# A change to a kernel

A Trainium2 kernel in raw Bass. Each change is traced through the code before it is run; then its result is given, and at the end why.

## The inputs

From the reference program:

~~~python
D_MODEL = 2048
BATCH = 1
SEQ = 256
DEPTH = 2
N_HEADS = 16
HEAD_DIM = D_MODEL // N_HEADS
BRANCH = N_HEADS * HEAD_DIM
PLE_DIM = 256
ROPE_THETA = 10000.0
SB_Q_BLOCK = 128
MOBA_BLOCK = 256
MOBA_TOPK = 3
MOBA_Q_CHUNK = 64
N_A = DEPTH // 2
N_B = DEPTH - N_A
DEEPNORM_ALPHA = (2.0 * DEPTH) ** 0.25
DEEPNORM_BETA = (8.0 * DEPTH) ** -0.25
LN_EPS = 1e-5
NEG_BIG = -1e30
kernel_name = 'yoco_stickbreak_moba_hybrid'
_drawn_inputs = setup_inputs
def setup_inputs(seed: int = 0) -> dict:
    key = jax.random.key(seed)
    ks = jax.random.split(key, 13)
    f32 = jnp.float32
    def nrm(k, shape, scale):
        return jax.random.normal(k, shape, f32) * scale
    return {
        'x': nrm(ks[0], (BATCH, SEQ, D_MODEL), 1.0),
        'p': nrm(ks[1], (DEPTH, BATCH, SEQ, PLE_DIM), 1.0),
        'w_in_a': nrm(ks[2], (N_A, D_MODEL, 4 * BRANCH), D_MODEL ** -0.5),
        'w_out_a': nrm(ks[3], (N_A, BRANCH, D_MODEL), BRANCH ** -0.5 * DEEPNORM_BETA),
        'w_kv': nrm(ks[4], (D_MODEL, 2 * BRANCH), D_MODEL ** -0.5),
        'ln_kv_g': 1.0 + nrm(ks[5], (D_MODEL,), 0.02),
        'ln_kv_b': nrm(ks[6], (D_MODEL,), 0.02),
        'w_in_b': nrm(ks[7], (N_B, D_MODEL, 2 * BRANCH), D_MODEL ** -0.5),
        'w_out_b': nrm(ks[8], (N_B, BRANCH, D_MODEL), BRANCH ** -0.5 * DEEPNORM_BETA),
        'ln_g': 1.0 + nrm(ks[9], (DEPTH, D_MODEL), 0.02),
        'ln_b': nrm(ks[10], (DEPTH, D_MODEL), 0.02),
        'w_ple': nrm(ks[11], (DEPTH, PLE_DIM, D_MODEL), PLE_DIM ** -0.5),
        'w_ple_gate': nrm(ks[12], (DEPTH, D_MODEL, D_MODEL), D_MODEL ** -0.5),
    }
def setup_inputs(seed=0):
    import zlib
    import numpy as np
    out = dict(_drawn_inputs(seed))
    spreads = {}
    factors = {'ln_kv_g': 8.0, 'ln_kv_b': 8.0}
    for name, (base, spread) in spreads.items():
        noise = np.random.default_rng([zlib.crc32(name.encode()), seed]).standard_normal(out[name].shape)
        drawn = base * np.exp(spread * noise) if base else spread * noise
        out[name] = jnp.asarray(drawn.astype(out[name].dtype))
    for name, factor in factors.items():
        out[name] = (out[name] * factor).astype(out[name].dtype)
    return out
~~~

## The kernel

This version passes the check below. Parts that the changes do not touch are left out, as marked.

~~~python
import math
from contextlib import ExitStack
import concourse.bass as bass
import numpy as np
from concourse import mybir
F32 = mybir.dt.float32
F32R = mybir.dt.float32r
BF16 = mybir.dt.bfloat16
ALU = mybir.AluOpType
ACT = mybir.ActivationFunctionType
AX = mybir.AxisListType
P = 128
NEG = -1e30
LN_EPS = 1e-5
COLS = 512
# ... lines 16 to 19 left out
def build(nc, xt, x, pt, w_in_a, w_out_a, w_kv, w_in_b, w_out_b, w_ple, w_ple_gate,
          ln_rows, ln_cols, rope, out):
    D, T = xt.shape
    TT = T // P
    KT = D // P
    DH = P
    HG = COLS // DH
    G = D // COLS
# ... lines 28 to 33 left out
    assert TT == 2 and PC == SPLITS and LAYERS == 2 and HG == 4 and G == 4
# ... lines 35 to 62 left out
    with ExitStack() as ctx:
        def sb(name, shape, dt=F32):
            return ctx.enter_context(nc.sbuf_tensor(name, [P, *shape], dt))
        def sem(name):
            return ctx.enter_context(nc.semaphore(name))
# ... lines 68 to 70 left out
        act0 = sb("act0", [2, KT, T], F32R)
# ... lines 72 to 75 left out
        q_parts = nc.alloc_sbuf_tensor_at("q_parts", [P, 2, HG, T], F32R, offset=big1_at)
        k_parts = nc.alloc_sbuf_tensor_at("k_parts", [P, 2, HG, P], F32R, offset=big1_at + 4 * 2 * HG * T)
        sp_parts = nc.alloc_sbuf_tensor_at("sp_parts", [P, 2, 2, 2, SC], F32R, offset=big1_at)
        w_parts = nc.alloc_sbuf_tensor_at("w_parts", [P, 2, 2, 2, T], F32R, offset=big1_at)
        heads = sb("heads", [3 * HG * T + 2 * 2 * SC])
# ... lines 81 to 84 left out
        stage = sb("stage", [HG * T])
        q1_parts = nc.alloc_sbuf_tensor_at("q1_parts", [P, 2, HG, P], F32R, offset=stage_at)
# ... lines 87 to 94 left out
        ln_col = sb("ln_col", [3, 2, KT])
# ... lines 96 to 104 left out
        aux = ctx.enter_context(nc.psum_tensor("aux", [P, 4 * COLS], F32))
        x2_spill = nc.dram_tensor("x2_spill", [T, D], F32).ap()
        tokens = "p (t n) -> p t n"
        qn, kn, vn_a, zn_a = (big0[:, i * TT * COLS:(i + 1) * TT * COLS].rearrange(tokens, t=TT)
                              for i in range(4))
        q_all = big0[:, :].rearrange("p (h t) -> p h t", t=T)
        sz_all = big1[:, :].rearrange("p (h t) -> p h t", t=T)
        x_raw = big1[:, :].rearrange("p (k t) -> p k t", t=T)
        res = [big1[:, :].rearrange(tokens, t=TT), big0[:, :].rearrange(tokens, t=TT)]
        ple = [big0[:, :].rearrange(tokens, t=TT), big1[:, :].rearrange(tokens, t=TT)]
        HT = HG * T
        kT = heads[:, 0:HT].rearrange("p (h t) -> p h t", t=T)
        qT = heads[:, HT:2 * HT].rearrange("p (h t) -> p h t", t=T)
        prob = heads[:, 2 * HT:2 * HT + 4 * SC].rearrange("p (b h c) -> p b h c", b=2, c=SC)
        gt = heads[:, 2 * HT + 4 * SC:].rearrange("p (h t) -> p h t", t=T)
        gain = heads[:, 0:D]
        offset = heads[:, D:2 * D]
        rope_tmp = heads[:, 0:HT].rearrange("p (t h d) -> p t h d", t=TT, d=DH)
        roped_out = heads[:, 2 * HT:3 * HT].rearrange("p (t h d) -> p t h d", t=TT, d=DH)
        roped_rows = heads[:, 2 * HT:3 * HT].rearrange(tokens, t=TT)
        stage_kt = stage[:, :].rearrange("p (k t) -> p k t", t=T)
        stage_tn = stage[:, :].rearrange(tokens, t=TT)
        p_raw = stage[:, 0:PIECE_K * T].rearrange("p (k t) -> p k t", t=T)
        neg_upper_raw, neg_ones_raw = stage[:, 0:P], stage[:, P:2 * P]
        k1_parts = act1[:, :, KT - HG:KT, :]
        w1_parts = k1_parts.rearrange("p s (b h) t -> p s b h t", b=2)
        p_act = act0[:, :, KT - PIECE_K:KT, :]
        aux_b = aux[:, :].rearrange("p (b n) -> p b n", n=COLS)
        aux_kt = [aux[:, 0:HT].rearrange("p (k t) -> p k t", t=T),
                  aux[:, HT:2 * HT].rearrange("p (k t) -> p k t", t=T)]
        def acc_of(parity):
            if isinstance(parity, int):
                return acc[:, parity * 2 * COLS:(parity + 1) * 2 * COLS].rearrange(tokens, t=TT)
            return acc[:, bass.ts(parity, 2 * COLS)].rearrange(tokens, t=TT)
        def quarter(ap, c):
            return ap[:, HG * c:HG * c + HG] if isinstance(c, int) else ap[:, bass.ds(c * HG, HG)]
        def columns(ap, c):
            return ap[:, :, COLS * c:COLS * c + COLS] if isinstance(c, int) else ap[:, :, bass.ts(c, COLS)]
        def scores_of(b):
            return aux_b[:, 2 * b:2 * b + 2, 0:SC]
        w_landed = [sem(f"dma_w_landed{i}") for i in range(RAWS)]
        x_landed = [sem(f"dma_x_landed{i}") for i in range(PC)]
        tables_landed = sem("dma_tables_landed")
        res_landed = [sem(f"dma_res_landed{i}") for i in range(G)]
        p_landed = sem("dma_p_landed")
        ln_rows_landed = sem("dma_ln_rows_landed")
        x2_spilled = sem("dma_x2_spilled")
        out_stored = sem("dma_out_stored")
        consts_done = sem("pool_consts_done")
        rstd_done = sem("pool_rstd_done")
        gained = sem("pool_gained")
        x1_ready = sem("pool_x1_ready")
        q_group_ready = sem("pool_q_group_ready")
        masks_done = sem("act_masks_done")
        hi_ready = sem("act_hi_ready")
        act_hi = sem("act_operand_hi")
        p_hi = sem("act_p_hi")
        qT_ready = sem("act_qT_ready")
        kT_ready = sem("act_kT_ready")
        abs_done = sem("act_abs_done")
        exp_done = sem("act_exp_done")
        ln_done = sem("act_ln_done")
        probs_raw = sem("act_probs_raw")
        w_ready = sem("act_w_ready")
        sp_hi = sem("act_sp_hi")
        q_hi = sem("act_q_hi")
        k_hi = sem("act_k_hi")
        v_hi = sem("act_v_hi")
        weights_hi = sem("act_weights_hi")
        sz_ready = sem("act_sz_ready")
        ple_evac = sem("act_ple_evac")
        sig_ready = sem("act_sig_ready")
        normed_1 = sem("act_normed_1")
        lo_ready = sem("dve_lo_ready")
        act_ready = sem("dve_operand_ready")
        p_ready = sem("dve_p_ready")
        chunk_evac = sem("dve_chunk_evac")
        tile_0_added = sem("dve_tile_0_added")
        masked = sem("dve_masked")
        sp_raw = sem("dve_sp_raw")
        sp_ready = sem("dve_sp_ready")
        sp_lo = sem("dve_sp_lo")
        q_lo = sem("dve_q_lo")
        k_lo = sem("dve_k_lo")
        v_lo = sem("dve_v_lo")
        weights_lo = sem("dve_weights_lo")
        gated = sem("dve_gated")
        rope_mul = sem("dve_rope_mul")
        roped = sem("dve_roped")
        neg_max_ready = sem("dve_neg_max_ready")
        inv_ready = sem("dve_inv_ready")
        probs_ready = sem("dve_probs_ready")
        stats_done = sem("dve_stats_done")
        moments_done = sem("dve_moments_done")
        var_done = sem("dve_var_done")
        shift_done = sem("dve_shift_done")
        normed_0 = sem("dve_normed_0")
        full_ready = sem("dve_full_ready")
        x2_sum = sem("dve_x2_sum")
        x2_ready = sem("dve_x2_ready")
        piece_used = sem("pe_piece_used")
        tile_0_done = sem("pe_tile_0_done")
        qT_psum = sem("pe_qT_psum")
        kT_psum = sem("pe_kT_psum")
        scores_ready = sem("pe_scores_ready")
        cum_ready = sem("pe_cum_ready")
        probsT_psum = sem("pe_probsT_psum")
        pv_done = sem("pe_pv_done")
        zT_psum = sem("pe_zT_psum")
        lnT_psum = sem("pe_lnT_psum")
        x2T_psum = sem("pe_x2T_psum")
        block = ctx.enter_context(nc.Block())
        @block.sync
        def _(sp):
            def load(n, r, matrix, j, c):
                rows = matrix[j * PIECE_K * P:(j + 1) * PIECE_K * P, :]
                cols = rows[:, c * COLS:(c + 1) * COLS] if isinstance(c, int) else rows[:, bass.ts(c, COLS)]
                if not isinstance(n, int) or n >= RAWS:
                    sp.wait_ge(lo_ready, n - RAWS + 1)
                sp.dma_start(raw[:, r % RAWS], cols.rearrange("(k p) n -> p k n", p=P)) \
                    .then_inc(w_landed[r % RAWS], 16)
            def load_chunk(n, base, matrix, c):
                for j in range(PC):
                    load(n + j, (base + j) % SPLITS, matrix, j, c)
            wa = w_in_a[0]
            for j in range(PC):
                sp.dma_start(x_raw[:, PIECE_K * j:PIECE_K * (j + 1), :],
                             xt[j * PIECE_K * P:(j + 1) * PIECE_K * P, :].rearrange("(k p) t -> p k t", p=P)) \
                    .then_inc(x_landed[j], 16)
                load(j, j, wa, j, 0)
            load_chunk(PC, 0, wa, G)
            with sp.Fori(0, G - 1) as g:
                n = g * (4 * PC) + 2 * PC
                load_chunk(n, 0, wa, g + 2 * G)
                load_chunk(n + PC, 0, wa, g + 3 * G)
                load_chunk(n + 2 * PC, 0, wa, g + 1)
                load_chunk(n + 3 * PC, 0, wa, g + 1 + G)
            load_chunk(N_OUT[0] - 2 * PC, 0, wa, 3 * G - 1)
            load_chunk(N_OUT[0] - PC, 0, wa, 4 * G - 1)
            def load_out_ple_gate(layer, w_out):
                n = N_OUT[layer]
                for i, (c, j) in enumerate(OUT_ORDER):
                    load(n + i, (n + i) % SPLITS, w_out, j, c)
                for c in range(G):
                    load(N_PLE[layer] + c, (N_PLE[layer] + c) % SPLITS, w_ple[layer], 0, c)
                with sp.Fori(0, G) as c:
                    load_chunk(c * PC + N_GATE[layer], N_GATE[layer], w_ple_gate[layer], c)
            load_out_ple_gate(0, w_out_a[0])
            with sp.Fori(0, 2 * G) as c:
                load_chunk(c * PC + N_Q, N_Q, w_in_b[0], c)
            with sp.Fori(0, G) as g:
# ... lines 256 to 269 left out
        def _(pool):
# ... lines 271 to 297 left out
            def gain_and_offset(layer):
                pool.wait_ge(ln_rows_landed, 32 * (layer + 1))
                for c in range(G):
                    x1 = columns(res[layer], c)
                    row = lambda r: r[:, c * COLS:(c + 1) * COLS].unsqueeze(1).broadcast_to((P, TT, COLS))
                    pool.wait_ge(lnT_psum, (2 * G if layer else 0) + c + 1)
# ... lines 304 to 311 left out
            pool.dma_start(ln_col[:, :, :, :], ln_cols).then_inc(tables_landed, 16)
# ... lines 313 to 338 left out
        def _(act):
# ... lines 340 to 352 left out
            def operand_hi(dst, src, c):
                nc.scalar.activation(quarter(dst[:, 0], c), src, ACT.Copy).then_inc(act_hi, 1)
            def copy_qT(k, dst):
                act.wait_ge(qT_psum, k + 1)
                nc.scalar.activation(dst, aux_kt[0], ACT.Copy, scale=SCALE).then_inc(qT_ready, 1)
            def q_copies(k):
                act.wait_ge(qT_psum, k + 1)
                nc.scalar.activation(qT[:, :, P:T], aux_kt[0][:, :, P:T], ACT.Copy, scale=SCALE).then_inc(qT_ready, 1)
                nc.scalar.activation(q_parts[:, 0], aux_kt[0], ACT.Copy, scale=SCALE).then_inc(q_hi, 1)
            def k_copies(k):
                act.wait_ge(kT_psum, k + 1)
                nc.scalar.activation(kT[:, :, P:T], aux_kt[1][:, :, P:T], ACT.Copy).then_inc(kT_ready, 1)
                nc.scalar.activation(k_parts[:, 0], aux_kt[1][:, :, 0:P], ACT.Copy).then_inc(k_hi, 1)
# ... lines 366 to 372 left out
            def k_copies_b(k):
                act.wait_ge(kT_psum, k + 1)
                nc.scalar.activation(kT[:, :, 0:P], aux_kt[1][:, :, 0:P], ACT.Copy).then_inc(kT_ready, 1)
                nc.scalar.activation(k1_parts[:, 0], aux_kt[1], ACT.Copy).then_inc(k_hi, 1)
# ... lines 377 to 382 left out
            def exp_abs(k, b):
# ... lines 384 to 386 left out
                nc.scalar.activation(prob[:, b], prob[:, b], ACT.Exp, scale=-1.0).then_inc(exp_done, 1)
            def log_1p(k):
                for b in range(2):
                    act.wait_ge(exp_done, k * 2 + (b + 1))
                    nc.scalar.activation(prob[:, b], prob[:, b], ACT.Ln, bias=1.0).then_inc(ln_done, 1)
# ... lines 392 to 406 left out
            def softmax_exp(k, b):
                act.wait_ge(neg_max_ready, (k - G) * 2 + (b + 1))
                for t in range(TT):
                    for h in range(2):
                        lo, hi = (0, P) if t == 0 else (P, SC)
                        i = 2 * t + h
                        last = nc.scalar.activation(prob[:, b, h, lo:hi], aux_b[:, 2 * b + h, lo:hi], ACT.Exp,
                                                    bias=neg_max[:, b, i:i + 1],
                                                    accum_out=row_sum[:, b, i:i + 1])
                last.then_inc(probs_raw, 1)
            def probsT_copies(k, b):
                act.wait_ge(probsT_psum, (k - G) * 2 + (b + 1))
                s = scores_of(b)
                nc.scalar.activation(prob[:, b, :, T:SC], s[:, :, T:SC], ACT.Copy).then_inc(w_ready, 1)
                nc.scalar.activation(w1_parts[:, 0, b], s[:, :, 0:T], ACT.Copy).then_inc(weights_hi, 1)
            for j in range(PC):
                act.wait_ge(x_landed[j], 16)
                part = slice(PIECE_K * j, PIECE_K * (j + 1))
                nc.scalar.activation(act0[:, 0, part], x_raw[:, part], ACT.Copy).then_inc(act_hi, 1)
                split(j, j)
            act.wait_ge(consts_done, 12)
            nc.scalar.activation(neg_upper[:, :], neg_upper_raw, ACT.Copy)
            nc.scalar.activation(neg_ones[:, :], neg_ones_raw, ACT.Copy).then_inc(masks_done, 1)
            def after_k(k):
                return {4: [lambda: q_copies(k)]}
            def after_v(k):
                return {2: [lambda: k_copies(k)], 4: [lambda: exp_abs(k, 0)],
                        5: [lambda: exp_abs(k, 1), lambda: log_1p(k)],
                        6: [lambda: softplus_hi(k, 0)], 7: [lambda: softplus_hi(k, 1), lambda: values_hi(k)]}
            def after_z(k):
                return {3: [lambda: stick_weights(k, 0)],
                        4: [lambda: stick_weights(k, 1), lambda: stick_weights_hi(k, 0)],
                        5: [lambda: stick_weights_hi(k, 1)]}
            def gate_group(k):
                return {2: [lambda: silu_z_group(k)], 3: [lambda: gated_hi(k, k)]}
            pieces(0, 0)
            pieces(PC, 0, after_k(0))
            with act.Fori(0, G - 1) as g:
                n = g * (4 * PC) + 2 * PC
                pieces(n, 0, after_v(g))
                pieces(n + PC, 0, after_z(g))
                pieces(n + 2 * PC, 0, gate_group(g))
                pieces(n + 3 * PC, 0, after_k(g + 1))
            pieces(N_OUT[0] - 2 * PC, 0, after_v(G - 1))
            pieces(N_OUT[0] - PC, 0, after_z(G - 1))
            def split_p(layer):
                act.wait_ge(p_landed, 16 * (layer + 1))
                act.wait_ge(piece_used, N_OUT[layer])
                nc.scalar.activation(p_act[:, 0], p_raw, ACT.Copy).then_inc(p_hi, 1)
            def ple_out(layer, c):
                act.wait_ge(piece_used, N_PLE[layer] + c + 1)
                src = (aux if c < 2 else acc)[:, (c % 2) * 2 * COLS:(c % 2 + 1) * 2 * COLS]
                nc.scalar.activation(columns(ple[layer], c), src.rearrange(tokens, t=TT), ACT.Copy) \
                    .then_inc(ple_evac, 1)
            def normalise(k, src, dst):
                act.wait_ge(shift_done, k + 1)
                nc.scalar.activation(dst[:, 1], src[:, 1], ACT.Identity, bias=shift[:, 1:2],
                                     scale=rstd[:, 1:2]).then_inc(normed_1, 1)
# ... lines 465 to 470 stand in the diff
                    act.wait_ge(x2_ready, c + layer * G)
                if layer == 0 and not isinstance(c, int):
                    act.wait_ge(x2T_psum, c)
                nc.scalar.activation(stage_tn, acc_of(parity), ACT.Sigmoid).then_inc(sig_ready, 1)
            def x2_hi(c):
                act.wait_ge(x2T_psum, c + 1)
                operand_hi(act1, aux_kt[0], c)
            def out_ple_gate(layer, after_out):
# ... lines 479 to 488 stand in the diff
                    2: full_step[2:3]})
                n = N_GATE[layer]
                pieces(n, n, {PC - 1: [lambda: sigmoid_gate(layer, 0, 0)]}, before={0: full_step[3:4]})
                with act.Fori(1, G - layer) as c:
                    pieces(c * PC + n, n, ({3: [lambda: x2_hi(c - 1)]} if layer == 0 else {})
                           | {PC - 1: [lambda: sigmoid_gate(layer, c, c % 2)]})
                if layer:
                    for t in range(TT):
                        act.wait_ge(*((tile_0_done, LAYERS + 1) if t == 0 else (piece_used, PIECES)))
                        act.wait_ge(x2_ready, 2 * G - 1)
                        nc.scalar.activation(stage_tn[:, t], acc_of((G - 1) % 2)[:, t], ACT.Sigmoid) \
                            .then_inc(sig_ready, 1)
            out_ple_gate(0, gate_group(G - 1))
            def ln_hi(c):
                full_hi(c + G, c)
            def normalise_x2(c):
                normalise(1, columns(res[0], c), v_or_z)
            pieces(N_Q, N_Q, {2: [lambda: x2_hi(G - 1)], 3: [lambda: normalise_x2(0)], 6: [lambda: ln_hi(0)]})
            with act.Fori(1, G) as c:
                pieces(c * PC + N_Q, N_Q, {2: [lambda: copy_qT(c + (G - 1), quarter(q_all, c - 1))],
                                           3: [lambda: normalise_x2(c)], 5: [lambda: ln_hi(c)]})
            pieces(N_Z, N_Z, {2: [lambda: copy_qT(2 * G - 1, quarter(q_all, G - 1))]})
            act.wait_ge(x2_spilled, 16 * G)
            with act.Fori(1, G) as c:
                pieces(c * PC + N_Z, N_Z,
                       {2: [lambda: silu_z(c + (G - 1), quarter(sz_all, c - 1), aux_kt[0])]})
            act.wait_ge(act_ready, S_KV + G)
            pieces(N_KV, N_KV, {2: [lambda: silu_z(2 * G - 1, quarter(sz_all, G - 1), aux_kt[0])],
                                5: [lambda: queries_hi_b(G)]})
            def after_v_b(k, n):
                return {2: [lambda: k_copies_b(k)], 4: [lambda: softmax_exp(k, 0)],
                        5: [lambda: softmax_exp(k, 1)], 7: [lambda: values_hi_b(k, n + PC)]}
            def after_k_b(k):
                return {0: [lambda: probsT_copies(k, 0)], 1: [lambda: probsT_copies(k, 1)],
                        4: [lambda: gated_hi(k, k - G)]}
            with act.Fori(0, G - 1) as g:
                n = g * (2 * PC) + (N_KV + PC)
                pieces(n, N_KV, after_v_b(g + G, n))
                pieces(n + PC, N_KV, after_k_b(g + G) | {5: [lambda: queries_hi_b(g + (G + 1))]})
            pieces(N_OUT[1] - PC, N_KV, after_v_b(2 * G - 1, N_OUT[1] - PC))
            out_ple_gate(1, after_k_b(2 * G - 1))
        @block.vector
        def _(dve):
            def split(n, r):
                dve.wait_ge(hi_ready, n + 1)
                nc.vector.tensor_tensor(w_lo[:, r], raw[:, r % RAWS], w_hi[:, r].bitcast(F32), ALU.subtract) \
                    .then_inc(lo_ready, 1)
            def pieces(n, base, after=None, count=PC, before=None):
                for j in range(count):
                    for step in (before or {}).get(j, ()):
# ... lines 539 to 543 left out
            def operand_lo(s, dst, src, c):
                dve.wait_ge(act_hi, s + 1)
# ... lines 546 to 550 left out
            def softplus(k, b):
# ... lines 552 to 555 left out
                for h in range(2):
                    diagonal = prob[:, b, h].rearrange("p (s c) -> p s c", c=P)[:, 0:3:2]
                    last = nc.vector.tensor_tensor(diagonal, diagonal,
                                                   past[:, :].unsqueeze(1).broadcast_to((P, 2, P)), ALU.mult)
                last.then_inc(sp_ready, 1)
# ... lines 561 to 567 left out
            def queries_lo(k):
                dve.wait_ge(q_hi, k + 1)
                nc.vector.scalar_tensor_tensor(out=q_parts[:, 1], in0=aux_kt[0], scalar=SCALE,
                                               in1=q_parts[:, 0].bitcast(F32), op0=ALU.mult, op1=ALU.subtract) \
                    .then_inc(q_lo, 1)
            def keys_lo(k):
                dve.wait_ge(k_hi, k + 1)
                nc.vector.tensor_tensor(k_parts[:, 1], aux_kt[1][:, :, 0:P], k_parts[:, 0].bitcast(F32),
# ... lines 576 to 596 left out
            for j in range(PC):
                dve.wait_ge(act_hi, j + 1)
                part = slice(PIECE_K * j, PIECE_K * (j + 1))
                nc.vector.tensor_tensor(act0[:, 1, part], x_raw[:, part], act0[:, 0, part].bitcast(F32),
# ... lines 601 to 616 left out
            def gate_steps(k):
                return {2: [lambda: gate_group(k, k, gt)], 3: [lambda: gated_lo(k, k, k + S_OUT[0])]}
            dve.wait_ge(consts_done, 12)
            pieces(0, 0, chunk_end(0, 0, qn))
            pieces(PC, 0, k_steps(0, PC))
            with dve.Fori(0, G - 1) as g:
                n = g * (4 * PC) + 2 * PC
                pieces(n, 0, v_steps(g, n))
                pieces(n + PC, 0, z_steps(g, n + PC))
                pieces(n + 2 * PC, 0, gate_steps(g) | chunk_end(n + 2 * PC, 0, qn))
                pieces(n + 3 * PC, 0, k_steps(g + 1, n + 3 * PC))
            n = N_OUT[0] - 2 * PC
            pieces(n, 0, v_steps(G - 1, n))
            pieces(n + PC, 0, z_steps(G - 1, n + PC))
            def add_residual(layer, c, used):
                dve.wait_ge(piece_used, N_OUT[layer] + used)
                dve.wait_ge(res_landed[c], 16 * (layer + 1))
                r = columns(res[layer], c)
                nc.vector.scalar_tensor_tensor(out=r, in0=r, scalar=ALPHA, in1=acc_of(c % 2),
                                               op0=ALU.mult, op1=ALU.add).then_inc(chunk_evac, 1)
                dve.wait_ge(chunk_evac, C_OUT[layer] + c + 1)
                statistics(r, c)
            def add_last_residual(layer):
                c = G - 1
                dve.wait_ge(res_landed[c], 16 * (layer + 1))
                r = columns(res[layer], c)
                for t, (done, count, added) in enumerate((
                        (tile_0_done, layer + 1, tile_0_added),
                        (piece_used, N_PLE[layer], chunk_evac))):
                    dve.wait_ge(done, count)
                    nc.vector.scalar_tensor_tensor(out=r[:, t], in0=r[:, t], scalar=ALPHA, in1=acc_of(c % 2)[:, t],
                                                   op0=ALU.mult, op1=ALU.add).then_inc(added, 1)
                    dve.wait_ge(added, layer + 1 if t == 0 else C_OUT[layer] + G)
                    stat = nc.vector.bn_stats(stats[:, t, c, :], r[:, t])
                stat.then_inc(stats_done, 1)
            def statistics(r, c):
                for t in range(TT):
                    s = stats[:, t, c, :] if isinstance(c, int) else stats[:, t, bass.ds(c, 1), :]
                    last = nc.vector.bn_stats(s, r[:, t])
                last.then_inc(stats_done, 1)
            def find_shift(k):
                dve.wait_ge(stats_done, G * (k + 1))
                for t in range(TT):
                    last = nc.vector.bn_aggr(moments[:, t], stats[:, t])
                last.then_inc(moments_done, 1)
                dve.wait_ge(moments_done, k + 1)
                nc.vector.tensor_scalar(var_eps[:, :], moments[:, :, 1], LN_EPS, None, ALU.add).then_inc(var_done, 1)
                dve.wait_ge(rstd_done, k + 1)
                nc.vector.scalar_tensor_tensor(out=shift[:, :], in0=moments[:, :, 0], scalar=-1.0, in1=rstd[:, :],
                                               op0=ALU.mult, op1=ALU.mult).then_inc(shift_done, 1)
                dve.wait_ge(shift_done, k + 1)
            def normalise(src, dst):
                nc.vector.tensor_scalar(dst[:, 0], src[:, 0], rstd[:, 0:1], shift[:, 0:1],
                                        ALU.mult, ALU.add).then_inc(normed_0, 1)
            def full_quarter(k, c, pair, which, s):
                dve.wait_ge(lnT_psum, k + 1)
                dve.wait_ge(act_ready, s)
                for i in range(HG):
                    if isinstance(c, int):
                        g, b = (ln_col[:, which, s, HG * c + i:HG * c + i + 1] for s in range(2))
                    else:
                        g, b = (ln_col[:, which, s, bass.ds(c * HG + i, 1)] for s in range(2))
                    last = nc.vector.tensor_scalar(stage_kt[:, i], aux_kt[pair][:, i], g, b, ALU.mult, ALU.add)
                last.then_inc(full_ready, 1)
            def full_lo(s, c):
                operand_lo(s, act0, stage_kt, c)
            def split_p(layer):
                dve.wait_ge(p_hi, layer + 1)
                nc.vector.tensor_tensor(p_act[:, 1], p_raw, p_act[:, 0].bitcast(F32), ALU.subtract) \
                    .then_inc(p_ready, 1)
            def add_ple(layer, c):
                e = c + layer * G
                r = columns(res[layer], c)
                dve.wait_ge(sig_ready, e + 1)
                dve.wait_ge(ple_evac, G * (layer + 1))
                nc.vector.tensor_tensor(stage_tn, stage_tn, columns(ple[layer], c), ALU.mult).then_inc(chunk_evac, 1)
                dve.wait_ge(chunk_evac, c + (C_GATE[layer] + 1))
                dve.wait_ge(x1_ready, e + 1)
                if layer:
                    nc.vector.tensor_tensor(r, r, stage_tn, ALU.add).then_inc(x2_ready, 1)
                else:
                    nc.vector.tensor_tensor(stage_tn, r, stage_tn, ALU.add).then_inc(x2_sum, 1)
                    dve.wait_ge(x2_sum, e + 1)
                    nc.vector.tensor_scalar(r, stage_tn, 1.0, None, ALU.mult).then_inc(x2_ready, 1)
                    statistics(stage_tn, c)
            def x2_lo(c):
                operand_lo(c + S_X2, act1, aux_kt[0], c)
            def out_ple_gate(layer, after_out):
                n = N_OUT[layer]
                s = S_GATE[layer]
                k = 2 * G * layer
                ends = {OUT_ORDER.index((c, PC - 1)): c for c in range(G)}
                x1 = [columns(res[layer], c) for c in range(G)]
                turned = [[lambda c=c: full_quarter(k + c, c, c % 2, layer, s + c), lambda c=c: full_lo(s + c, c)]
                          for c in range(G)]
                pieces(n, n, after_out | {12: [lambda: split_p(layer)]}, G * PC,
                       before={i: [lambda c=c, i=i: add_residual(layer, c, i + 1)] for i, c in ends.items()
                               if c < G - 1}
                       | {G * PC - 1: [lambda: add_last_residual(layer), lambda: find_shift(2 * layer)]
                          + [lambda r=r: normalise(r, r) for r in x1] + turned[0]})
                pieces(N_PLE[layer], N_PLE[layer], count=G,
                       before={0: turned[1], 2: turned[2]})
                n = N_GATE[layer]
                pieces(n, n, {PC - 1: [lambda: add_ple(layer, 0)]}, before={0: turned[3]})
                with dve.Fori(1, G - layer) as c:
                    pieces(c * PC + n, n, ({3: [lambda: x2_lo(c - 1)]} if layer == 0 else {})
                           | {PC - 1: [lambda: add_ple(layer, c)]})
                if layer:
                    c = G - 1
                    dve.wait_ge(ple_evac, 2 * G)
                    dve.wait_ge(x1_ready, 2 * G)
                    for t in range(TT):
                        r, gate = columns(res[1], c)[:, t], stage_tn[:, t]
                        dve.wait_ge(sig_ready, 2 * G + t)
                        nc.vector.tensor_tensor(gate, gate, columns(ple[1], c)[:, t], ALU.mult) \
                            .then_inc(chunk_evac, 1)
                        dve.wait_ge(chunk_evac, C_GATE[1] + G + t)
                        nc.vector.tensor_tensor(r, r, gate, ALU.add).then_inc(x2_ready, 1)
            out_ple_gate(0, gate_steps(G - 1))
            def rotate(n_end, parity):
                dve.wait_ge(piece_used, n_end)
                src = acc_of(parity).rearrange("p t (h d) -> p t h d", d=DH)
                first, second = src[:, :, :, 0:HALF], src[:, :, :, HALF:DH]
                cos, sin = (cos_sin[:, i].unsqueeze(2).broadcast_to((P, TT, HG, HALF)) for i in range(2))
                nc.vector.tensor_tensor(roped_out[:, :, :, 0:HALF], first, cos, ALU.mult)
                nc.vector.tensor_tensor(roped_out[:, :, :, HALF:DH], second, cos, ALU.mult)
                nc.vector.tensor_tensor(rope_tmp[:, :, :, 0:HALF], second, sin, ALU.mult).then_inc(rope_mul, 1)
                nc.vector.tensor_tensor(rope_tmp[:, :, :, HALF:DH], first, sin, ALU.mult).then_inc(chunk_evac, 1)
            def rotate_end(k, c_evac):
                dve.wait_ge(rope_mul, k + 1)
                dve.wait_ge(chunk_evac, c_evac)
                nc.vector.tensor_tensor(roped_out[:, :, :, 0:HALF], roped_out[:, :, :, 0:HALF],
                                        rope_tmp[:, :, :, 0:HALF], ALU.subtract)
                nc.vector.tensor_tensor(roped_out[:, :, :, HALF:DH], roped_out[:, :, :, HALF:DH],
                                        rope_tmp[:, :, :, HALF:DH], ALU.add).then_inc(roped, 1)
            def q_end(c, parity):
                return {PC - 1: [lambda: rotate(c * PC + (N_Q + PC), parity),
                                 lambda: rotate_end(c, c + (C_Q + 1))]}
            def normalise_x2(c):
                normalise(columns(res[0], c), v_or_z)
            def ln_quarter(c):
                return [lambda: full_quarter(c + G, c, 1, 2, c + S_KV), lambda: full_lo(c + S_KV, c)]
            dve.wait_ge(tables_landed, 32)
            pieces(N_Q, N_Q, {2: [lambda: x2_lo(G - 1), lambda: find_shift(1), lambda: normalise_x2(0)],
                               6: ln_quarter(0)} | q_end(0, 0))
            with dve.Fori(1, G) as c:
                pieces(c * PC + N_Q, N_Q, {3: [lambda: normalise_x2(c)], 5: ln_quarter(c)} | q_end(c, c % 2))
# ... lines 764 to 770 left out
            def row_max(k, b):
# ... lines 772 to 774 left out
                for t, (lo, hi) in enumerate(((0, P), (P, SC))):
                    last = nc.vector.tensor_reduce(out=neg_max[:, b, 2 * t:2 * t + 2],
                                                   in_=aux_b[:, 2 * b:2 * b + 2, lo:hi],
                                                   axis=AX.X, op=ALU.max, negate=True)
                last.then_inc(neg_max_ready, 1)
            def divide(k, b):
# ... lines 781 to 784 left out
                for t, (lo, hi) in enumerate(((0, P), (P, SC))):
                    part = prob[:, b, :, lo:hi]
                    last = nc.vector.tensor_tensor(
                        part, part, row_sum[:, b, 2 * t:2 * t + 2].unsqueeze(2).broadcast_to((P, 2, hi - lo)),
                        ALU.mult)
                last.then_inc(probs_ready, 1)
# ... lines 791 to 794 left out
            def keys_lo_b(k):
                dve.wait_ge(k_hi, k + 1)
                nc.vector.tensor_tensor(k1_parts[:, 1], aux_kt[1], k1_parts[:, 0].bitcast(F32),
# ... lines 798 to 825 left out
        def _(pe):
            def piece(n, r, operand, tiles, out_banks, first, final, by_token=False):
                pe.wait_ge(lo_ready, n + 1)
                order = [(i, t) for i in range(PIECE_K) for t in range(TT)]
                for i, t in sorted(order, key=lambda it: it[1]) if by_token else order:
                    hi, lo = (operand[:, s, tiles[i], t * P:(t + 1) * P] for s in range(2))
# ... lines 832 to 839 left out
            def chunk(n, base, operand, parity, c, quarters=None, after=None, last=False):
                if not isinstance(c, int) or c >= 2:
                    pe.wait_ge(chunk_evac, c - 1)
                for j in range(PC):
                    if quarters == S_X:
                        pe.wait_ge(act_ready, j + 1)
                    elif quarters is not None and j % 2 == 0:
                        pe.wait_ge(act_ready, quarters + j // 2 + 1)
                    piece(n + j, (base + j) % SPLITS, operand, range(PIECE_K * j, PIECE_K * (j + 1)),
                          acc_of(parity), j == 0, j == PC - 1, by_token=last and j == PC - 1)
                    for step in (after or {}).get(j, ()):
                        step()
            def transposes(src, dst, signal):
                for i in range(HG):
# ... lines 854 to 856 left out
                mm.then_inc(signal, 1)
            def q_turn(k, c):
# ... lines 859 to 861 left out
                transposes(qn, aux_kt[0], qT_psum)
            def k_turn(k, c):
                pe.wait_ge(chunk_evac, c + 1)
                transposes(kn, aux_kt[1], kT_psum)
# ... lines 866 to 902 left out
            def z_turn(k, c):
                pe.wait_ge(chunk_evac, c + 1)
                for i in range(HG):
                    for t in range(TT):
                        bank = aux_b[:, 2 * (i // 2) + 1]
                        at = (i % 2) * T + t * P
                        mm = nc.tensor.transpose(bank[:, at:at + P], zn_a[:, t, i * P:(i + 1) * P], ident[:, :])
                mm.then_inc(zT_psum, 1)
            def after_k(k, c):
                return {4: [lambda: q_turn(k, c - 1)]}
            def after_v(k, c):
                return {2: [lambda: k_turn(k, c - 1)], 4: [lambda: key_scores(k, 0)],
                        5: [lambda: key_scores(k, 1)]}
            def after_z(k, c):
                return {2: [lambda: cumulate(k, 0)], 3: [lambda: cumulate(k, 1)],
                        6: [lambda: weigh_values(k, 0, c - 1, v_parts, vn_a, w_parts)],
                        7: [lambda: weigh_values(k, 1, c - 1, v_parts, vn_a, w_parts)]}
            def z_step(k, c):
                return {2: [lambda: z_turn(k, c)]}
            pe.wait_ge(consts_done, 3)
            for _ in range(WARM_UPS):
                nc.tensor.matmul(aux[:, 0:P], neg_ones_raw, neg_ones_raw, start=True, stop=True)
            pe.wait_ge(consts_done, 12)
            chunk(0, 0, act0, 0, 0, quarters=S_X)
            chunk(PC, 0, act0, 1, 1, after=after_k(0, 1))
            pe.wait_ge(masks_done, 1)
            with pe.Fori(0, G - 1) as g:
                n = g * (4 * PC) + 2 * PC
                c = g * 4 + 2
                chunk(n, 0, act0, 0, c, after=after_v(g, c))
                chunk(n + PC, 0, act0, 1, c + 1, after=after_z(g, c + 1))
                chunk(n + 2 * PC, 0, act0, 0, c + 2, after=z_step(g, c + 1))
                chunk(n + 3 * PC, 0, act0, 1, c + 3, after=after_k(g + 1, c + 3))
            c = C_OUT[0] - 2
            chunk(c * PC, 0, act0, 0, c, after=after_v(G - 1, c))
            chunk((c + 1) * PC, 0, act0, 1, c + 1, after=after_z(G - 1, c + 1))
            def ln_turn(k, c, pair, layer, src):
                pe.wait_ge(normed_0, k + 1)
                pe.wait_ge(normed_1, k + 1)
                transposes(src if c is None else columns(src, c), aux_kt[pair], lnT_psum)
            def out_projection(layer, after_out):
                for i, (c, j) in enumerate(OUT_ORDER):
                    n = N_OUT[layer] + i
                    if j == 0:
                        pe.wait_ge(chunk_evac, C_OUT[layer] + c - 1)
                    if c == 0 and j % 2 == 0:
                        pe.wait_ge(act_ready, S_OUT[layer] + j // 2 + 1)
                    piece(n, n % SPLITS, act1, range(PIECE_K * j, PIECE_K * (j + 1)), acc_of(c % 2),
                          j == 0, j == PC - 1, by_token=i == G * PC - 1)
                    for step in after_out.get(i, ()):
                        step()
            def ple_and_gate(layer):
                k = 2 * G * layer
                s = S_GATE[layer]
                def turn(i):
                    if i < 2:
# ... lines 959 to 964 stand in the diff
                    n = N_PLE[layer] + c
                    if c >= 2:
                        pe.wait_ge(chunk_evac, C_OUT[layer] + c + 1)
                    banks = acc_of(c % 2) if c >= 2 else \
                        aux[:, c * 2 * COLS:(c + 1) * 2 * COLS].rearrange(tokens, t=TT)
                    piece(n, n % SPLITS, act0, range(KT - PIECE_K, KT), banks, True, True)
                    if c >= 1:
                        turn(c - 1)
                n, c0 = N_GATE[layer], C_GATE[layer]
                pe.wait_ge(ple_evac, layer * G + G - 1)
                chunk(n, n, act0, 0, c0, quarters=s, after={1: [lambda: turn(3)]})
                pe.wait_ge(ple_evac, layer * G + G)
                with pe.Fori(1, G - layer) as c:
                    chunk(c * PC + n, n, act0, c % 2, c + c0,
                          after={3: [lambda: x2_turn(c - 1)]} if layer == 0 else None)
                if layer:
                    c = G - 1
                    chunk(c * PC + n, n, act0, c % 2, c + c0, last=True)
            def x2_turn(c):
                pe.wait_ge(x2_ready, c + 1)
                pe.wait_ge(act_ready, c + S_X2)
                transposes(stage_tn, aux_kt[0], x2T_psum)
            out_projection(0, z_step(G - 1, C_OUT[0] - 1))
            ple_and_gate(0)
            def ln_step(c):
                if not isinstance(c, int):
                    pe.wait_ge(full_ready, c + G)
                ln_turn(c + G, None, 1, 0, v_or_z)
            def q_turn_b(c):
                pe.wait_ge(roped, c + 1)
                if isinstance(c, int) and c == 0:
                    pe.wait_ge(act_ready, S_X2 + G)
                else:
                    pe.wait_ge(qT_ready, c + G)
                transposes(roped_rows, aux_kt[0], qT_psum)
            def z_turn_b(c):
                pe.wait_ge(chunk_evac, c + (C_Z + 1))
                pe.wait_ge(sz_ready, c + G)
                transposes(v_or_z, aux_kt[0], zT_psum)
            def k_turn_b(k):
                pe.wait_ge(roped, k + 1)
                pe.wait_ge(gated, k)
                transposes(roped_rows, aux_kt[1], kT_psum)
            def query_scores(k, b):
                pe.wait_ge(kT_ready, k + 1)
                pe.wait_ge(q_group_ready, (k - G) + 1)
                pe.wait_ge(q_lo, k + 1)
                pe.wait_ge(k_lo, k + 1)
                for h in (2 * b, 2 * b + 1):
                    s = aux_b[:, h]
                    nc.tensor.matmul(s[:, 0:P], qT[:, h, 0:P], kT[:, h, 0:P], start=True, stop=True,
# ... lines 1016 to 1041 left out
            chunk(N_KV, N_KV, act0, 0, C_KV, quarters=S_KV, after={2: [lambda: z_turn_b(G - 1)]})
            pe.wait_ge(sz_ready, 2 * G)
            with pe.Fori(0, G - 1) as g:
                n = g * (2 * PC) + (N_KV + PC)
                c = g * 2 + (C_KV + 1)
                chunk(n, N_KV, act0, 1, c, after=after_v_b(g + G))
                chunk(n + PC, N_KV, act0, 0, c + 1, after=after_k_b(g + G, c))
            c = C_OUT[1] - 1
            chunk(N_OUT[1] - PC, N_KV, act0, 1, c, after=after_v_b(2 * G - 1))
            out_projection(1, after_k_b(2 * G - 1, c))
            ple_and_gate(1)
def kernel(x, p, w_in_a, w_out_a, w_kv, ln_kv_g, ln_kv_b, w_in_b, w_out_b, ln_g, ln_b, w_ple, w_ple_gate):
# ... lines 1054 to 1057 left out
    tiles = d // P
    half = P // 2
    inv_freq = np.float32(10000.0) ** (-np.arange(half, dtype=np.float32) / np.float32(half))
# ... lines 1061 to 1064 left out
    arrays = {
# ... lines 1066 to 1072 left out
        "ln_cols": np.ascontiguousarray(by_feature.reshape(3, 2, tiles, P).transpose(3, 0, 1, 2)),
        "rope": np.ascontiguousarray(rope.reshape(2, seq // P, P, half).transpose(2, 0, 1, 3)),
# ... lines 1075 to 1083 left out
~~~

## The check

Each version is built for the chip and then run in the instruction-level simulator with its race detector on. The run must end, and the outputs must be finite and agree with the reference within bounds. A version can fail by a data race, a semaphore race, a deadlock, NaN or inf, wrong values, a read of memory that it has not written, or a refusal by the build. The simulator fills memory that was never written with NaN and refuses most reads of bytes that still belong to an earlier tile.

## Change 1, to the kernel above

~~~diff
--- before.py
+++ after.py
@@ -465,6 +465,13 @@
             def full_hi(k, c):
                 act.wait_ge(full_ready, k + 1)
                 operand_hi(act0, stage_kt, c)
+            def affine_hi(layer, c):
+                act.wait_ge(lnT_psum, 2 * G * layer + c + 1)
+                for i in range(HG):
+                    g, b = (ln_col[:, layer, j, HG * c + i:HG * c + i + 1] for j in range(2))
+                    last = nc.scalar.activation(act0[:, 0, HG * c + i], aux_kt[c % 2][:, i], ACT.Identity,
+                                                bias=b, scale=g)
+                last.then_inc(act_hi, 1)
             def sigmoid_gate(layer, c, parity):
                 act.wait_ge(piece_used, c * PC + (N_GATE[layer] + PC))
                 if not isinstance(c, int) or c + layer > 0:
@@ -479,10 +486,9 @@
                 n = N_OUT[layer]
                 pieces(n, n, after_out | {12: [lambda: split_p(layer)]}, G * PC)
                 n = N_PLE[layer]
-                k = 2 * G * layer
                 x1 = [columns(res[layer], c) for c in range(G)]
                 ple_step, full_step = ([lambda c=c: ple_out(layer, c) for c in range(G)],
-                                       [lambda c=c: full_hi(k + c, c) for c in range(G)])
+                                       [lambda c=c: affine_hi(layer, c) for c in range(G)])
                 pieces(n, n, count=G, before={
                     0: ple_step[0:1] + [lambda r=r: normalise(2 * layer, r, r) for r in x1]
                     + ple_step[1:2] + full_step[0:1] + ple_step[2:3] + full_step[1:2] + ple_step[3:4],
@@ -959,6 +965,7 @@
                         pe.wait_ge(ple_evac, layer * G + i + 1)
                     else:
                         pe.wait_ge(full_ready, k + i - 1)
+                        pe.wait_ge(act_hi, s + i - 1)
                     ln_turn(k + i, i, i % 2, layer, res[layer])
                 pe.wait_ge(p_ready, layer + 1)
                 for c in range(G):
~~~

### Trace

1. The hunks in order:
   - Hunk 1 adds `affine_hi(layer, c)` on ScalarE. It waits on `lnT_psum`, reads `aux_kt[c % 2]` and `ln_col`, writes four tiles of `act0[:, 0]`, and increments `act_hi` once.
   - Hunk 2 drops `k` and puts `affine_hi` in `full_step` in place of `full_hi`.
   - Hunk 3 adds `pe.wait_ge(act_hi, s + i - 1)` in `turn(i)` for the later turns.

2. Shapes and legality. `act0[:, 0, HG * c + i]` is [128, 256] F32R in SBUF, and `aux_kt[c % 2][:, i]` is [128, 256] fp32 in PSUM. Scale and bias are [128, 1] SBUF slices, a form that `normalise` already uses with `ACT.Identity`. For c=3, i=3 the tile is 15, inside KT=16. `layer` is 0 or 1, inside the 3 of `ln_col`. The operands are legal.

3. Is `ln_col` loaded when ScalarE reads it? Pool's DMA increments `tables_landed`, and the printed DVE wait on 32 stands after layer 0's outer projection. An earlier wait must order the read. ScalarE runs `normalise` first, which waits on `shift_done`; DVE raises that in `find_shift`. Between `find_shift` and DVE's own first `ln_col` read no table wait is printed, so whatever orders DVE's read precedes `shift_done` and reaches ScalarE too.

4. Are the counts right? `full_lo(s + c, c)` waits for `act_hi` at s+c+1. Each `affine_hi` increments once, like the old `operand_hi`, so quarter 0 gives s+1 and quarter 3 gives s+4. Turn 2 waits for s+1 (quarter 0, `aux_kt[0]`) and turn 3 for s+2 (quarter 1, `aux_kt[1]`). Beside them, `full_ready` at k+1 and k+2 covers DVE's reads. Overwriting of a pair by PE is closed for both readers.

5. Can this deadlock? ScalarE's order is ple 0, normalise, ple 1, affine 0, ple 2, affine 1, ple 3. PE's order is pieces 0 and 1, turn 0, piece 2, turn 1, piece 3, turn 2. Turn 2 needs affine 0, which needs turn 0. Affine 3 needs turn 3, at the same place as before, where the old version waited for `full_ready`, itself later than `lnT_psum`. The new wait is weaker, so no cycle arises.

6. Is `act0` overwritten early? Quarter 3 shares tiles with `p_act`. Turn 3 comes after all four PLE pieces on PE, and matmuls complete in order, so `lnT_psum` at k+4 covers their reads. The other quarters are last read in the earlier projections. `stage_kt` loses ScalarE as a reader, while DVE's `full_lo` still precedes its next overwrite in queue order, with `act_ready` waited on.

7. Values. ScalarE rounds one fused multiply-add and DVE rounds in its own way, but `operand_lo` takes the residue of `stage_kt` against the actual high part. High plus low still represents the DVE value, so the numerical difference is negligible.

8. Who reads `aux_kt[0]` after turn 0? HT is 4*256 = 1024 fp32, so the pair covers banks 0 and 1 of `aux` on all 128 partitions. In layer 0, k=0, ScalarE's `affine_hi(0, 0)` starts on `lnT_psum` >= 1. DVE's `full_quarter` starts on `dve.wait_ge(lnT_psum, k + 1)`, also 1, with `act_ready` at s already reached by earlier work. Tiles i=0,1 lie in bank 0 and i=2,3 in bank 1 for both engines.

9. Does anything separate these reads? `full_ready` used to hold ScalarE back, and then ScalarE read `stage_kt` in SBUF. Now ScalarE has no wait on `full_ready`, and DVE waits on `act_hi` only in `full_lo`, after its PSUM reads. The same holds for c=1 on banks 2 and 3, c=2 on banks 0 and 1, and c=3 and layer 1 again. The Trainium skill (PSUM — Partial Sum Buffer) states that ScalarE and VectorE on one bank and quadrant at once collide, reads against reads included, and that colliding reads mostly return wrong data.

10. Other printed pairs are kept apart: `queries_lo` waits on `q_hi`, `keys_lo` on `k_hi`, `softmax_exp` on `neg_max_ready`, and `z_turn` uses banks 1 and 3. Step 9's pair has no such edge.

11. Weighing: counts, hazards on `act0`, values and progress close. What remains is the unordered ScalarE and DVE reading of one PSUM bank, first at layer 0, quarter 0, released by the same increment. The forecast is a PSUM bank conflict. The residual doubt is whether the detector counts two reads.

Verdict before the run: it fails with a data race (chance of passing: 35 in 100).

### Result

The version failed with a data race.

~~~text
PsumBankConflict: PSUM bank conflict (core 0): DVE READ(aux) and the earlier Activation READ(aux) both use PSUM bank 4, partitions 0-31, and nothing orders them: the earlier instruction is Activation instruction #263 and engine DVE is only synchronized with Activation instructions through #257.
Prior Instruction I-1709 : ACT Activation out=[dt.float32r@act0_set+256:[[8192, 128], [1, 256]]] in=[dt.float32@aux_set+256:[[2048, 128], [1, 256]], dt.float32@ln_col_set+17:[[96, 128], [1, 1]], dt.float32@ln_col_set+1:[[96, 128], [1, 1]], 0] func=ActivationFunctionType.Identity 
Current Instruction I-3226 : DVE TensorScalarPtr wait:S[dve_operand_ready]>=12 out=[dt.float32@stage_set:[[1024, 128], [1, 256]]] in=[dt.float32@aux_set:[[2048, 128], [1, 256]], dt.float32@ln_col_set:[[96, 128], [1, 1]], dt.float32@ln_col_set+16:[[96, 128], [1, 1]]] op0=AluOpType.mult reverse0=False op1=AluOpType.add reverse1=False apply_transpose=False is_tensor_scalar_addr=False is_scalar_tensor_tensor=False is_tensor_tensor_scan=False negate_second_output=False 
~~~

## Trying a fix

Step 9 found it: DVE I-3226 in `full_quarter` and Activation I-1709 (#263) in `affine_hi` read `aux` bank 4 unordered; DVE's synchronization ends at #257. `turned` can place DVE after `act_hi`, while making ScalarE wait for `full_ready` would restore the dependence the change removed.

~~~diff
--- before.py
+++ after.py
@@ -714,5 +714,6 @@
                 ends = {OUT_ORDER.index((c, PC - 1)): c for c in range(G)}
                 x1 = [columns(res[layer], c) for c in range(G)]
-                turned = [[lambda c=c: full_quarter(k + c, c, c % 2, layer, s + c), lambda c=c: full_lo(s + c, c)]
+                turned = [[lambda c=c: dve.wait_ge(act_hi, s + c + 1),
+                           lambda c=c: full_quarter(k + c, c, c % 2, layer, s + c), lambda c=c: full_lo(s + c, c)]
                           for c in range(G)]
                 pieces(n, n, after_out | {12: [lambda: split_p(layer)]}, G * PC,
~~~

`affine_hi` for quarter c raises `act_hi` to s+c+1, the count `full_lo` already requires, so all four quarters of both layers become ordered. `affine_hi` needs turn c, which needs `full_ready` only from quarter c-2, so no cycle appears. `ln_quarter` still calls `full_quarter` without the new wait, as its `full_hi` depends on `full_ready`. The remaining risk is a hidden fault involving left-out lines or the two engines' rounding. Chance of passing: 90 in 100.

The patched version failed with a data race.

~~~text
RaceCondition: Single-core race (core 0)
READ(stage) without proper synchronization with prior op WRITE(stage) which is DVE instruction #282, but this READ is only synchronized with DVE instructions through #278.
Prior Instruction I-3227 : DVE TensorScalarPtr wait:S[dve_operand_ready]>=12 out=[dt.float32@stage_set:[[1024, 128], [1, 256]]] in=[dt.float32@aux_set:[[2048, 128], [1, 256]], dt.float32@ln_col_set:[[96, 128], [1, 1]], dt.float32@ln_col_set+16:[[96, 128], [1, 1]]] op0=AluOpType.mult reverse0=False op1=AluOpType.add reverse1=False apply_transpose=False is_tensor_scalar_addr=False is_scalar_tensor_tensor=False is_tensor_tensor_scan=False negate_second_output=False 
[cut]
~~~

### A second try, on top of the first

The run shows the first fault gone: DVE gets past the bank 4 reads, and a fault they hid now appears. The message is cut before the current instruction; it says a READ of `stage` follows the WRITE by DVE #282 (I-3227), synchronized only through #278. The printed reader is `full_lo`, which passes `stage_kt` to `operand_lo`. DVE queue order does not make the write visible. Formerly `full_hi` waited on `full_ready` before raising `act_hi`, so the `act_hi` wait covered DVE's own writes. Hunk 2 put `affine_hi` there, which follows only `lnT_psum`, so `act_hi` no longer carries them. A repair has to make DVE wait on `full_ready` at k+c+1 between the two lambdas of `turned`. `ln_quarter` needs nothing, since `ln_hi` still calls `full_hi`.

~~~diff
--- before.py
+++ after.py
@@ -715,5 +715,6 @@
                 x1 = [columns(res[layer], c) for c in range(G)]
                 turned = [[lambda c=c: dve.wait_ge(act_hi, s + c + 1),
-                           lambda c=c: full_quarter(k + c, c, c % 2, layer, s + c), lambda c=c: full_lo(s + c, c)]
+                           lambda c=c: full_quarter(k + c, c, c % 2, layer, s + c),
+                           lambda c=c: dve.wait_ge(full_ready, k + c + 1), lambda c=c: full_lo(s + c, c)]
                           for c in range(G)]
                 pieces(n, n, after_out | {12: [lambda: split_p(layer)]}, G * PC,
~~~

`full_quarter` raises `full_ready` once per call: 1 to 4 in layer 0, 5 to 8 in `ln_quarter`, 9 to 12 in layer 1. With k = 2 * G * layer, the awaited k+c+1 is exactly the increment just issued, so it cannot deadlock. `act_ready` from `full_lo` then carries the `stage` writes to PE and later to `sigmoid_gate`. Another ordering that ScalarE used to inherit from `full_ready` in left-out lines remains the main risk. Chance of passing: 88 in 100.

The patched version passed the check.

The pass confirms both faults cured; no chip ran it. The `act_hi` wait gives up overlap: DVE reads no tile of a quarter until ScalarE has read all four, though the pair spans two banks. "A repair has to make DVE wait on `full_ready` at k+c+1 between the two lambdas" is too strict: the end of `full_quarter` would serve too. What `operand_lo` reads and signals rests on left-out lines.

## Why change 1 failed

By the Trainium skill (PSUM — Partial Sum Buffer), unordered engines may not share a bank and quadrant, reads included; on a chip, overlapping reads raise error 1004 and mostly return wrong data. By VectorE: DVE Perf Modes, queue order does not make a same-engine read after write safe. Before the change, `full_hi`'s wait on `full_ready` protected against both faults, and its operand was in SBUF.

The trace in hindsight. The forecast was right, and steps 8 and 9 decided it. The result settles the doubt of step 11: the detector counts two reads.

Step 3 rested on a guess about an earlier wait, and step 7 on the left-out body of `operand_lo`. Steps 6 and 7 also omitted that `full_lo` had lost its proof that DVE's `stage_kt` writes were complete. The first try missed this too, and its run exposed it; the patched version restores the proof with the `full_ready` wait.

To carry over. When one engine's operand moves from an SBUF copy back to the PSUM source, check that every access of another engine to the same bank and quadrant, reads included, is ordered against it. Check also whether the dropped wait was what proved some other write complete for a later read, a read on the writing engine included.
